# A change to a kernel

A Trainium2 kernel in Tile for eight cores. Each change is traced through the code before it is run; then its result is given, and at the end why.

## The inputs

From the reference program:

~~~python
D_MODEL = 1024
BATCH = 1
SEQ = 512
DEPTH = 2
D_MIX = 1024
MLA_HEADS = 8
QK_NOPE = 64
QK_ROPE = 32
QK_HEAD = QK_NOPE + QK_ROPE
V_HEAD = 64
Q_LORA = 384
KV_LORA = 256
MLA_WIDTH = MLA_HEADS * V_HEAD
ROPE_THETA = 10000.0
Q_BLOCK = 128
POOL_WINDOWS = (2, 4, 8, 16)
POOL_GROUPS = len(POOL_WINDOWS)
POOL_WIDTH = D_MIX - MLA_WIDTH
POOL_GROUP_DIM = POOL_WIDTH // POOL_GROUPS
D_IN = Q_LORA + KV_LORA + QK_ROPE + POOL_WIDTH
D_FF = 2816
EPS = 1e-6
kernel_name = "hybrid_mla_pool_macaron_encoder"
_drawn_inputs = setup_float32
def setup_float32(seed: int = 0) -> dict:
    key = jax.random.key(0)
    ks = jax.random.split(key, 20)
    f32 = jnp.float32
    def w(k, shape, fan_in):
        return jax.random.normal(k, shape, f32) * (fan_in ** -0.5)
    def gain(k, shape):
        return 1.0 + 0.02 * jax.random.normal(k, shape, f32)
    return {
        "x": jax.random.normal(ks[0], (BATCH, SEQ, D_MODEL), f32),
        "ffn1_norm": gain(ks[1], (DEPTH, D_MODEL)),
        "ffn1_w_gu": w(ks[2], (DEPTH, D_MODEL, 2 * D_FF), D_MODEL),
        "ffn1_w_down": w(ks[3], (DEPTH, D_FF, D_MODEL), D_FF),
        "mix_norm": gain(ks[4], (DEPTH, D_MODEL)),
        "w_in": w(ks[5], (DEPTH, D_MODEL, D_IN), D_MODEL),
        "q_lat_norm": gain(ks[6], (DEPTH, Q_LORA)),
        "kv_lat_norm": gain(ks[7], (DEPTH, KV_LORA)),
        "w_uq": w(ks[8], (DEPTH, Q_LORA, MLA_HEADS * QK_HEAD), Q_LORA),
        "w_uk": w(ks[9], (DEPTH, KV_LORA, MLA_HEADS * QK_NOPE), KV_LORA),
        "w_uv": w(ks[10], (DEPTH, KV_LORA, MLA_HEADS * V_HEAD), KV_LORA),
        "q_norm": gain(ks[11], (DEPTH, QK_HEAD)),
        "k_norm": gain(ks[12], (DEPTH, QK_HEAD)),
        "w_pool": w(ks[13], (DEPTH, POOL_GROUPS, POOL_GROUP_DIM, POOL_GROUP_DIM), POOL_GROUP_DIM),
        "pool_scale": gain(ks[14], (DEPTH, POOL_WIDTH)),
        "w_out": w(ks[15], (DEPTH, D_MIX, D_MODEL), D_MIX),
        "ffn2_norm": gain(ks[16], (DEPTH, D_MODEL)),
        "ffn2_w_gu": w(ks[17], (DEPTH, D_MODEL, 2 * D_FF), D_MODEL),
        "ffn2_w_down": w(ks[18], (DEPTH, D_FF, D_MODEL), D_FF),
    }
def setup_float32(seed=0):
    import zlib
    import numpy as np
    out = dict(_drawn_inputs(seed))
    spreads = {}
    factors = {'ffn1_norm': 4.879,
     'mix_norm': 3.926,
     'q_lat_norm': 8.0,
     'kv_lat_norm': 8.0,
     'q_norm': 8.0,
     'k_norm': 8.0,
     'pool_scale': 4.023,
     'ffn2_norm': 6.246}
    for name, (base, spread) in spreads.items():
        noise = np.random.default_rng([zlib.crc32(name.encode()), seed]).standard_normal(out[name].shape)
        drawn = base * np.exp(spread * noise) if base else spread * noise
        out[name] = __import__('jax').numpy.asarray(drawn.astype(out[name].dtype))
    for name, factor in factors.items():
        out[name] = (out[name] * factor).astype(out[name].dtype)
    return out
def setup_inputs():
    return {k: jnp.asarray(v).astype(jnp.bfloat16) for k, v in setup_float32(0).items()}
~~~

## The kernel

This version passes the check below. Parts that the changes do not touch are left out, as marked.

~~~python
import numpy as np
import ml_dtypes
import concourse.bass as bass
from concourse import mybir
ALL = ("core_a", "core_b", "hbm")
BF = mybir.dt.bfloat16
F32 = mybir.dt.float32
F16 = mybir.dt.float16
I32 = mybir.dt.int32
ACT = mybir.ActivationFunctionType
ALU = mybir.AluOpType
AX = mybir.AxisListType
GROUPS = [list(range(8))]
EPS = 1e-6
HID = 352
LAT = {"P": 0.2, "V": 0.13, "S": 0.2, "G": 0.15}
def input_shard_spec():
    return {
        "ffn1_w_down": (None, ALL, None),
        "ffn2_w_down": (None, ALL, None),
        "w_uq": (None, None, ALL),
        "w_uk": (None, None, ALL),
        "w_uv": (None, None, ALL),
        "w_pool": (None, ("core_a", "core_b"), None, "hbm"),
        "pool_scale": (None, ALL),
    }
def _rope_table():
    pos = np.arange(512, dtype=np.float32)
    inv = (10000.0 ** (-np.arange(0, 32, 2, dtype=np.float32) / 32)).astype(np.float32)
    ang = pos[:, None] * inv[None, :]
    c, s = np.cos(ang), np.sin(ang)
    tab = np.concatenate([c, c, -s, s], axis=1).astype(np.float32)
    return np.ascontiguousarray(tab.reshape(4, 128, 64).transpose(1, 0, 2))
def _band_table():
    out = np.zeros((8, 128, 5, 128), np.float32)
    for core in range(8):
        w = (2, 4, 8, 16)[core // 2]
        left, right = w // 2, w - 1 - w // 2
        full = np.zeros((512, 512), np.float32)
        for i in range(512):
            lo, hi = max(i - left, 0), min(i + right + 1, 512)
            full[lo:hi, i] = 1.0 / (hi - lo)
            full[i, i] -= 1.0
        blk = lambda a, b: full[a * 128 : a * 128 + 128, b * 128 : b * 128 + 128]
        out[core] = np.stack([blk(0, 0), blk(1, 1), blk(3, 3), blk(1, 0), blk(0, 1)], axis=1)
    return out.astype(ml_dtypes.bfloat16)
class Ev:
    def __init__(self):
        self.t = None
class Sched:
    def __init__(self):
        self.free = {"P": 0.0, "V": 0.0, "S": 0.0, "G": 0.0}
        self.threads = []
        self.n = 0
        self.prio = 0
    def spawn(self, gen, t, prio=None):
        ev = Ev()
        prio = self.prio if prio is None else prio
        self.n += 1
        self._next({"gen": gen, "prio": prio, "n": self.n, "ev": ev}, t, None)
        return ev
    def _next(self, th, t, eng):
        self.now = t + LAT.get(eng, 0.0)
        caller, self.prio = self.prio, th["prio"]
        now = self.now
        try:
            th["req"] = th["gen"].send(eng)
        except StopIteration:
            th["ev"].t = now
# ... lines 70 to 72 left out
        if isinstance(th["req"], tuple):
            th["req"], th["sp"] = {th["req"][0]: th["req"][1]}, th["req"][2] if len(th["req"]) > 2 else 0
        else:
            th["sp"] = th["req"].pop(None, 0) if isinstance(th["req"], dict) else 0
        same = eng == "P" and isinstance(th["req"], dict) and "P" in th["req"]
        th["t"] = t if same else self.now
        self.threads.append(th)
    def run(self):
        while self.threads:
            best = None
            for th in self.threads:
                r = th["req"]
                if isinstance(r, Ev):
                    if r.t is None:
                        continue
                    key = (max(th["t"], r.t), -1, 0, th["n"])
                    eng = None
                elif isinstance(r, float):
                    key, eng = (th["t"] + r, -1, 0, th["n"]), None
                else:
                    eng = min(r, key=lambda e: max(th["t"], self.free[e]) + r[e])
                    key = (max(th["t"], self.free[eng]), th["sp"], th["prio"], th["n"])
                if best is None or key < best[0]:
                    best = (key, th, eng)
            key, th, eng = best
            self.threads.remove(th)
            if eng is None:
                self._next(th, key[0], None)
            else:
                end = key[0] + th["req"][eng]
                self.free[eng] = end
                self._next(th, end, eng)
def kernel(tc, ins, outs):
    nc = tc.nc
# ... lines 107 to 111 left out
    sc = Sched()
    with (
        tc.sbuf_pool(name="const", bufs=1) as cp,
        tc.sbuf_pool(name="wts", bufs=1) as wp,
        tc.sbuf_pool(name="act", bufs=2) as ap,
        tc.sbuf_pool(name="st", bufs=2) as stp,
        tc.psum_pool(name="ps", bufs=1) as pp,
    ):
        def bank(tag, dtype=F32, shape=None):
            return pp.tile(shape or [128, 512], dtype, tag=tag, bufs=1, name="bk" + tag)
        ident = cp.tile([128, 128], BF, name="ident")
        s.dma_start(out=ident[:], in_=ident_d[:, :])
        xrow = [ap.tile([128, 1024], BF, tag=f"fin{j}", bufs=1, name=f"xrow{j}") for j in range(4)]
        sp.dma_start(out=xrow[0][:], in_=ins["x"][0, 0:128, :])
        gsrc = cp.tile([48, 128], BF, name="gsrc")
        for n, key in enumerate(("ffn1_norm", "mix_norm", "ffn2_norm")):
# ... lines 128 to 131 left out
        x0 = cp.tile([128, 4, 128], BF, name="x0")
        id16 = cp.tile([128, 128], F16, name="id16")
        id8 = cp.tile([128, 128], F16, name="id8")
        sel = cp.tile([128, 64], F16, name="sel")
        ones = cp.tile([128, 128], BF, name="ones")
        lones = cp.tile([128, 2], BF, name="lones")
        warm = cp.tile([128, 128], BF, name="warm")
        epsb = cp.tile([128, 1], F32, name="epsb")
        tabd = cp.tile([128, 2], F32, name="tabd")
        epsc = cp.tile([128, 2], F32, name="epsc")
        gains = cp.tile([128, 3, 2, 8], F32, name="gains")
        wgu = [wp.tile([128, 8, 2, 384], BF, name=f"wgu{i}") for i in range(3)]
        wdn = [wp.tile([128, 3, 1024], BF, name=f"wdn{i}") for i in range(3)]
# ... lines 145 to 159 left out
        def dn_dmas(f):
            l, key = f // 2, ("ffn1", "ffn2")[f % 2]
            dsrc = ins[key + "_w_down"][l]
            return [
                lambda t=t, k=k: sp.dma_start(out=wdn[f % 3][0:k, t, :], in_=dsrc[t * 128 : t * 128 + k, :])
                for t, k in ((0, 128), (1, 128), (2, 96))
            ]
        rope = cp.tile([128, 4, 64], F32, name="rope")
        band = cp.tile([128, 5, 128], BF, name="band")
        mixw = [{}, {}]
        win = wp.tile([128, 8, 1184], BF, name="win")
        def mix_dmas(l):
            m, o = mixw[l], []
            def tile(key, shape):
                m[key] = wp.tile(shape, BF, name=f"{key}_{l}")
                return m[key]
            def dma(dst, src, at=None):
                o.append((dst[0:1] if at is None else at, lambda: sp.dma_start(out=dst, in_=src)))
            wic = ins["w_in"][l].rearrange("(c p) n -> p c n", p=128)
            m["win"] = win
            uq, ukv = tile("uqb", [128, 3, 96]), tile("ukvb", [128, 2, 128])
            latg, qk = tile("latg", [128, 5]), tile("qkb", [128, 2, 96])
            pool, psb, wo = tile("pool", [128, 64]), tile("psb", [128, 1]), tile("out", [128, 1024])
            for c in range(8):
# ... lines 184 to 191 left out
            dma(psb[64:128, :], ins["pool_scale"][l].unsqueeze(1), psb[64:65, :])
            dma(qk[:, 0, :], ins["q_norm"][l].partition_broadcast(128), qk[0:1, 0, 0:1])
            dma(qk[:, 1, :], ins["k_norm"][l].partition_broadcast(128), qk[0:1, 1, 0:1])
            if l == 0:
                dma(rope[:], rope_d[:, :, :], rope[0:1, 0, 0:1])
# ... lines 197 to 205 left out
        def gate(*tiles):
            yield ("G", 0.1)
            for t in tiles:
                nc.gpsimd.memset(t, 0.0)
# ... lines 210 to 223 left out
        def loader():
            for t0, dt, groups in load_plan:
                if t0 > sc.now:
                    yield float(t0 - sc.now)
                for grp in groups:
                    if isinstance(grp, tuple):
                        grp[1].t = sc.now
                        continue
                    if isinstance(grp, Ev):
                        yield grp
                        continue
                    yield from gate(*[g[0] for g in grp])
                    for g in grp:
                        g[1]()
                    yield float(dt)
        def pairs(items, n):
            return [items[i : i + n] for i in range(0, len(items), n)]
        gud = lambda f: [(wgu[f % 3][0:1, cc * 2, h, 0:1], d) for (cc, h), d in zip(
            [(cc, h) for cc in range(4) for h in range(2)], gu_dmas(f))]
        dnd = lambda f: [(wdn[f % 3][0:1, t, 0:1], d) for t, d in enumerate(dn_dmas(f))]
        ffn0_done = Ev()
        on_dve = ((1, 0), (1, 1), (1, 2), (2, 0), (2, 1), (3, 0), (3, 1), (3, 2))
        pgo = [Ev(), Ev()]
        load_plan = [
            (8.0, 1.5, mix_dmas(0) + [("set", pgo[0])]),
# ... lines 249 to 253 left out
        def prep_mix(l):
            m = mixw[l]
            E = lambda dv, ds: {"V": dv, "S": ds}
            def ev(e, dst, src, scale=None):
                if e == "S":
                    s.activation(dst, src, ACT.Copy, scale=1.0 if scale is None else scale)
                elif scale is None:
                    v.tensor_copy(dst, src)
                else:
                    v.tensor_scalar(dst, src, scale, None, ALU.mult)
            lg = wp.tile([128, 5], F32, name=f"latgf{l}")
            ev((yield E(0.07, 0.2)), lg[:], m["latg"][:])
            m["uq"] = wp.tile([128, 3, 128], F16, name=f"wuq{l}")
            m["ukv"] = wp.tile([128, 2, 128], F16, name=f"wukv{l}")
# ... lines 268 to 273 left out
            m["ps"] = wp.tile([128, 1], F32, name=f"pscale{l}")
            ev((yield E(0.07, 0.2)), m["ps"][64:128, :], m["psb"][64:128, :])
            g = wp.tile([128, 2, 96], F32, name=f"qkg{l}")
            ev((yield E(0.15, 0.2)), g[:, 0, :], m["qkb"][:, 0, :], 1.0 / 16)
            ev((yield E(0.15, 0.2)), g[:, 1, :], m["qkb"][:, 1, :], float(np.sqrt(96.0)))
            tab = wp.tile([128, 4, 256], F32, name=f"qktab{l}")
# ... lines 280 to 290 left out
        def rsqrt(val, n, o):
            y = stp.tile([128, n], I32, tag=f"rs0_{n}", bufs=4, name="rs0")
            yield ("V", 0.08)
            v.tensor_scalar(y[:], val.bitcast(I32), -0.5, float(0x5F1FFFF9), ALU.mult, ALU.add)
            y = y[:].bitcast(F32)
            for it, (k0, k1) in enumerate(((-0.703952253, 0.703952253 * 2.38924456), (-0.5, 1.5))):
                a = stp.tile([128, n], F32, tag=f"rsa_{n}", bufs=4, name="rsa")
                b = stp.tile([128, n], F32, tag=f"rsb_{n}", bufs=4, name="rsb")
                y1 = stp.tile([128, n], F32, tag=f"rsy_{n}_{it}", bufs=4, name="rsy")
                yield ("V", 0.08)
                v.tensor_tensor(a[:], y, y, ALU.mult)
                yield ("V", 0.08)
                v.scalar_tensor_tensor(b[:], a[:], k0, val, ALU.mult, ALU.mult)
                yield ("V", 0.08)
                v.scalar_tensor_tensor(y1[:], b[:], k1, y, ALU.add, ALU.mult)
                y = y1[:]
            o[0] = y
        blocks = [
            [("aa", 0), ("pz", 0), ("la", 0)],
            [("ao", 0), ("xf", 1)],
            [("aa", 1), ("xf", 2), ("aa", 2), ("pz", 1), ("la", 1)],
            [("ao", 1), ("xf", 3)],
            [("aa", 3), ("fin", 0)],
        ]
        opened = {(k, j): Ev() for b in blocks for k in b for j in range(4)}
        cur = {"i": -1}
        def buffer(kind, j):
            if kind in ("aa", "ao"):
                return ap.tile([128, 8, 128], F16, tag="recv", bufs=8, name="recv")
            if kind == "xf":
                return ap.tile([128, 8, 128], F16, tag="xa", bufs=8, name="xa")
            if kind == "pz":
                return ap.tile([128, 8, 16], F16, tag=f"pz{j}", bufs=1, name="pz")
            if kind == "la":
                return ap.tile([128, 8, 96], F16, tag=f"la{j}", bufs=1, name="la")
            if j == 3:
                return wgu[1][0:64].rearrange("p c h n -> p (c h n)")[:, 0:2048].rearrange("p (R f) -> p R f", R=8)
            return ap.tile([128, 8, 128], BF, tag=f"fin{j}", bufs=1, name="fin")
        def open_block():
            cur["i"] += 1
            if cur["i"] == len(blocks):
                return
            keys = [(k, j) for k in blocks[cur["i"]] for j in range(4)]
            cur["buf"] = {key: buffer(key[0][0], key[1]) for key in keys}
            cur["cm"] = tc.collective(
                replica_groups=GROUPS, shared_outs=[b[:] for b in cur["buf"].values()], sems=len(keys)
            )
            cur["cc"] = cur["cm"].__enter__()
            cur["sem"] = dict(zip(keys, cur["cc"].sems))
            for key in keys:
                opened[key].t = sc.now
        def broadcast(key, src, out, **pat):
            yield opened[key]
            yield ("G", 0.1)
            dst = cur["buf"].pop(key)
            sem = cur["sem"][key]
            inc = cur["cc"].remote_dma_broadcast_einops(dst[:], src, remote_sem=sem, **pat)
            cur["cc"].wait_inc(sem, inc, acquire=[dst[:]])
            out.append(dst)
            if not cur["buf"]:
                cur["cm"].__exit__(None, None, None)
                open_block()
        def copy(e, dst, src, **kw):
            if e == "S":
                s.activation(dst, src, ACT.Copy, **kw)
            else:
                v.tensor_copy(dst, src)
        def eng(e):
            return v if e == "V" else nc.gpsimd
        def scaled(e, dst, src, scale):
            if e == "S":
                s.activation(dst, src, ACT.Copy, scale=scale)
            else:
                eng(e).tensor_scalar(dst, src, scale, None, ALU.mult)
        xT, xa = {}, {}
        tables = {}
        phases = {}
        for l in range(2):
            for kind in (1, 2):
                on = Ev()
                phases[("q", l, kind)] = {"on": on, "off": Ev(), "left": 6 if kind == 1 else 4}
            tables[l] = {"tanh": Ev(), "exp": Ev(), "nexp": 4, "nproj": 0, "exp_on": Ev(), "tanh_on": Ev()}
        def switch(after, func, ev):
            for e in after if isinstance(after, list) else [after]:
                yield e
            yield ("S", 1.35, -1)
            s.activation(tabd[:, 0:1], epsb[:], func)
            ev.t = sc.now
        def rnorm(j, kind, l, ps, o):
            if kind == 2 or (kind == 1 and j >= 2):
                ph = phases[("q", l, kind)]
                yield ph["on"]
                rt = stp.tile([128, 16], F32, tag="nrt", bufs=4, name="nrt")
                yield ("S", 0.2, -1)
                s.activation(rt[:], ps[:], ACT.Sqrt, scale=1.0 / 1024, bias=epsb[:])
                ph["left"] -= 1
                if ph["left"] == 0:
                    ph["off"].t = sc.now
                y = stp.tile([128, 16], F32, tag="nry", bufs=4, name="nry")
                yield ("V", 0.17, -2)
                v.reciprocal(y[:], rt[:])
                o[0] = y[:]
            else:
                val = stp.tile([128, 16], F32, tag="val", bufs=4, name="val")
                yield ("V", 0.08)
                v.tensor_scalar(val[:], ps[:], 1.0 / 1024, EPS, ALU.mult, ALU.add)
                yield from rsqrt(val[:], 16, o)
        def sumsq_rows(j, x, ps):
            sq = ap.tile([128, 8, 16], BF, tag=f"sq{j}", bufs=1, name="sq")
            yield ("S", 0.2, -2)
            s.activation(sq[:], x[:], ACT.Square)
            yield ("P", 0.2, -2)
            for c in range(8):
                pe.matmul(ps[:], lhsT=ones[:], rhs=sq[:, c, :], start=(c == 0), stop=(c == 7))
        def gain(kind, l):
            return gains[:, kind, l, :].unsqueeze(2).to_broadcast([128, 8, 16])
        def norm_gather(j, kind, l):
            x = xT[j]
            xg = ap.tile([128, 8, 16], F32, tag="xg", bufs=3, name="xg")
            def gained():
                yield gready
                yield ("V", 0.2)
                v.tensor_tensor(xg[:], x[:], gain(kind, l), ALU.mult)
            eg = sc.spawn(gained(), sc.now - 0.15)
            ps = bank(f"a{j}", F32, [128, 16])
            yield from sumsq_rows(j, x, ps)
            o = [None]
            yield from rnorm(j, kind, l, ps, o)
            yield eg
            xn = ap.tile([128, 8, 16], F16, tag=f"xn{j}", bufs=2, name="xn")
            yield ("V", 0.2)
            v.tensor_tensor(xn[:], xg[:], o[0].unsqueeze(1).to_broadcast([128, 8, 16]), ALU.mult)
            o = []
            yield from broadcast(
                (("xf", 2 * l + kind // 2), j), xn[:].rearrange("p c r -> p (c r)"), o, repeat="R p f -> S p R f"
            )
            dst = o[0]
            xa[j] = lambda c: dst[:, :, c * 16 : c * 16 + 16]
            yield 1.7
        def first_norm(j):
            xr = xrow[j]
            junk = ap.tile([128, 1024], BF, tag=f"part{j}", bufs=1, name="xjunk")
            ss = stp.tile([128, 1], F32, tag="xss", bufs=4, name="xss")
            yield ("S", 1.0)
            s.activation(junk[:], xr[:], ACT.Square, accum_out=ss[:])
            val = stp.tile([128, 1], F32, tag="xval", bufs=4, name="xval")
            yield ("V", 0.08)
            v.tensor_scalar(val[:], ss[:], 1.0 / 1024, EPS, ALU.mult, ALU.add)
            o = [None]
            yield from rsqrt(val[:], 1, o)
            xs = ap.tile([128, 8, 128], F16, tag="recv", bufs=8, name="xs")
            yield ("V", 0.35)
            v.tensor_scalar(xs[:].rearrange("p c d -> p (c d)"), xr[:], o[0], None, ALU.mult)
            pta, ptb = bank(f"a{j}", F16, [128, 5, 128]), bank(f"b{j}", F16, [128, 3, 128])
            dst = ap.tile([128, 8, 128], F16, tag="xa", bufs=8, name="xa")
# ... lines 446 to 448 left out
            def ev_v():
                yield ("V", 0.76, -1)
                v.tensor_tensor(
                    dst[:, 0:5, :], pta[:], g[:, 0:5].unsqueeze(2).to_broadcast([128, 5, 128]), ALU.mult
                )
            def ev_s():
                for c in range(3):
                    yield ("S", 0.25, -1)
                    s.activation(dst[:, 5 + c, :], ptb[:, c, :], ACT.Copy, scale=g[:, 5 + c : 6 + c])
            for lo, hi, ps, ev in ((0, 5, pta, ev_v), (5, 8, ptb, ev_s)):
                yield ("P", 0.1 * (hi - lo), -1)
                for c in range(lo, hi):
                    pe.transpose(ps[:, c - lo, :], xs[:, c, :], id16[:])
                evs.append(sc.spawn(ev(), sc.now))
            for e in evs:
                yield e
            xa[j] = lambda c: dst[:, c, :]
        def load_xT(j):
            pt = bank(f"b{j}", BF, [128, 128])
            yield ("P", 0.1)
            pe.transpose(pt[:], x0[:, j, :], ident[:])
            t = ap.tile([128, 8, 16], F32, tag=f"xT{j}", bufs=2, name="xT")
            yield ("V", 0.2)
            v.tensor_copy(t[:], pt[:].rearrange("p (r c) -> p c r", c=8))
            xT[j] = t
        def evac_reduce(key, j, mm, dur, idm, pr, last=False, on_pe=True):
            part = ap.tile([128, 8, 8, 16], F16, tag=f"part{j}", bufs=1, name="part")
            evs = []
            def evac(ps, hf, eng):
                e = yield (eng or {"S": 0.48, "V": 0.6})
                src = ps[:].rearrange("p c (S r) -> p S c r", r=16)
                copy(e, part[:, :, hf * 4 : hf * 4 + 4, :], src)
            for hf in range(2):
                ps = bank(("a", "b")[hf] + str(j), F32, [128, 4, 128])
                yield ("P", dur * 4, pr)
                for c in range(4):
                    mm(ps[:, c, :], hf * 4 + c)
                evs.append(sc.spawn(evac(ps, hf, None), sc.now))
            yield evs[0]
            yield evs[1]
            if key[0] == "ao":
                done = tables[key[1]]
                done["nproj"] += 1
                if done["nproj"] >= 2 and done["nexp"] == 0 and done["exp"].t is None:
                    done["exp"].t = sc.now
            o = []
            yield from broadcast((key, j), part[:].rearrange("p S c r -> p S (c r)"), o, rearrange="R p S f -> S p R f")
            recv = o[0]
            arrive = sc.now + 1.85
            if j not in xT:
                yield from load_xT(j)
            yield float(max(0.0, arrive - sc.now))
            if on_pe:
                red = bank(f"a{j}", F32, [128, 128])
                yield ("P", 0.53, -1)
                for r in range(8):
                    pe.matmul(red[:], lhsT=idm[:], rhs=recv[:, r, :], start=(r == 0), stop=(r == 7))
            else:
                red = ap.tile([128, 128], F32, tag="red", bufs=2, name="red")
                yield ("V", 1.14)
                v.tensor_reduce(red[:], recv[:].rearrange("p R f -> p f R"), AX.X, ALU.add)
            k = 8.0 if idm is id8 and not on_pe else 1.0
            yield ("V", 0.2, -2)
            rv = red[:].rearrange("p (c r) -> p c r", c=8)
            if last:
                xo = ap.tile([128, 16, 8], BF, tag=f"xo{j}", bufs=1, name="xo")
# ... lines 515 to 517 left out
            xn = ap.tile([128, 8, 16], F32, tag=f"xT{j}", bufs=2, name="xT")
            v.scalar_tensor_tensor(xn[:], rv, k, xT[j][:], ALU.mult, ALU.add)
            xT[j] = xn
        def ffn(f, j, last=False):
            pr = 10 + 10 * f
            w, x = wgu[f % 3], xa[j]
            ba, bb = bank(f"a{j}", F32, [128, 2, 2, 128]), bank(f"b{j}", F32, [128, 2, 1, 128])
            th = ap.tile([128, 3, 128], F32, tag="th", bufs=2, name="th")
            sg = ap.tile([128, 3, 128], F32, tag="sg", bufs=3, name="sg")
            h = ap.tile([128, 3, 128], F16, tag=f"h{j}", bufs=1, name="h")
            def silu(t0, t1, ps):
                n = t1 - t0
                if f % 2 == 1:
                    yield tables[f // 2]["tanh_on"]
                yield ("S", 0.05 + 0.105 * n)
                s.activation(th[:, t0:t1], ps[:, 0], ACT.Tanh, scale=0.5)
                if f % 2 == 0 and j == 3 and t1 == 3:
                    tables[f // 2]["tanh"].t = sc.now
                yield ("V", 0.06 + 0.135 * n)
                v.scalar_tensor_tensor(sg[:, t0:t1], th[:, t0:t1], 1.0, ps[:, 0], ALU.add, ALU.mult)
                yield ("V", 0.06 + 0.135 * n)
                v.scalar_tensor_tensor(h[:, t0:t1], sg[:, t0:t1], 1.0 / 32, ps[:, 1], ALU.mult, ALU.mult)
            evs = []
            for t in range(3):
                for hh in range(2):
                    ps = ba[:, hh, t, :] if t < 2 else bb[:, hh, 0, :]
                    yield ("P", 0.53, pr)
                    for c in range(8):
# ... lines 546 to 552 left out
                if t == 1:
                    evs.append(sc.spawn(silu(0, 2, ba), sc.now))
                if t == 2:
                    evs.append(sc.spawn(silu(2, 3, bb), sc.now))
            yield evs[0]
            yield evs[1]
            if f == 0 and j == 3:
                ffn0_done.t = sc.now
            def mm(ps, c):
                for t in range(3):
                    k = 128 if t < 2 else 96
                    pe.matmul(
                        ps,
                        lhsT=wdn[f % 3][0:k, t, c * 128 : c * 128 + 128],
                        rhs=h[0:k, t, :],
                        start=(t == 0),
                        stop=(t == 2),
                    )
            yield from evac_reduce(("aa", f), j, mm, 0.2, id8, pr - 5, last, on_pe=(f, j) not in on_dve)
        heads = {
            "prow": wp.tile([128, 4, 128], F16, name="prow"),
            "qkT": wp.tile([128, 2, 4, 128], F16, name="qkT"),
            "vb": wp.tile([128, 4, 66], F16, name="vb"),
            "qk": wp.tile([128, 4, 2, 97], F16, name="qk"),
        }
        nc.gpsimd.memset(heads["qkT"][96:97, 1, :, :], -1.0)
        nc.gpsimd.memset(heads["vb"][:, :, 64:65], 1.0)
        mx = []
        for l in range(2):
            d = {"front": [Ev() for _ in range(4)], "prow_ev": [Ev() for _ in range(4)]}
            d["ay"] = [ap.tile([128, 128], F16, tag=f"ay{j}", bufs=2, name="ay") for j in range(4)]
            d.update(heads)
            mx.append(d)
        def pool(l, j):
            m, d = mixw[l], mx[l]
            prow, ay = d["prow"], d["ay"][j]
            for jj in range(max(0, j - 1), min(4, j + 2)):
                yield d["prow_ev"][jj]
            pm = bank(f"a{j}", F32, [128, 128])
            terms = [(j, 0 if j == 0 else (2 if j == 3 else 1))]
            if j < 3:
                terms.append((j + 1, 3))
# ... lines 595 to 599 left out
            mxd = ap.tile([128, 128], F16, tag="mxd", bufs=4, name="mxd")
            yield ("S", 0.16)
            s.activation(mxd[:], pm[:], ACT.Copy)
            py = bank(f"a{j}", F32, [128, 128])
            yield ("P", 0.07, 3)
            pe.matmul(py[64:128, :], lhsT=m["pool"][:], rhs=mxd[:], start=True, stop=True)
            yield ("S", 0.25)
            s.activation(ay[64:128, :], py[64:128, :], ACT.Copy, scale=m["ps"][64:128, :])
        def front(l, j):
            m, d, x = mixw[l], mx[l], xT[j]
            win = m["win"]
            lsq = ap.tile([128, 5, 128], BF, tag="lsq", bufs=2, name="lsq")
            lat = ap.tile([128, 6, 128], F16, tag="lat", bufs=2, name="lat")
            pr = 18 + 20 * l
            hi = -3 if j == 3 else -1
            rn = [None]
            pss = bank(f"a{j}", F32, [128, 16])
            def norm():
                yield from sumsq_rows(j, x, pss)
                yield from rnorm(j, 1, l, pss, rn)
            xg = ap.tile([128, 8, 16], F16, tag=f"xn{j}", bufs=2, name="xg16")
            e = yield ({"V": 0.2, "G": 0.7} if j < 3 else ("V", 0.2, -3))
            eng(e).tensor_tensor(xg[:], x[:], gain(1, l), ALU.mult)
            en = sc.spawn(norm(), sc.now - 0.33)
            def z(ps, n0):
                for c in range(8):
                    pe.matmul(ps, lhsT=win[:, c, n0 : n0 + 128], rhs=xg[:, c, :], start=(c == 0), stop=(c == 7))
            def prow():
                yield en
                za = bank(f"a{j}", F32, [128, 4, 16])
                for g in range(4):
                    yield ("P", 0.2, pr + 3)
                    z(za[:, g, :], 672 + 128 * g)
                zs = ap.tile([128, 4, 2, 16], F16, tag=f"zs{j}", bufs=1, name="zs")
                yield ("V", 0.2)
                v.tensor_tensor(
                    zs[:],
                    za[:].unsqueeze(2).to_broadcast([128, 4, 2, 16]),
                    rn[0].unsqueeze(1).unsqueeze(1).to_broadcast([128, 4, 2, 16]),
                    ALU.mult,
                )
# ... lines 641 to 654 left out
            for t in range(6):
                yield ("P", 0.2, pr - 3 if j < 3 else -1)
                z(zb[:, t, :], 128 * t if t < 5 else 544)
            lb = ap.tile([128, 6, 16], F16, tag=f"lb{j}", bufs=1, name="lb")
            yield en
            yield ("V", 0.17, -2)
            v.tensor_tensor(lb[:], zb[:], rn[0].unsqueeze(1).to_broadcast([128, 6, 16]), ALU.mult)
            ep = sc.spawn(prow(), sc.now)
            o = []
            yield from broadcast((("la", l), j), lb[:].rearrange("p t r -> p (t r)"), o, repeat="R p f -> S p R f")
# ... lines 665 to 668 left out
            def squares():
                e = yield ({"V": 0.41, "S": 0.62, "G": 1.7} if j < 3 else {"V": 0.41, "S": 0.62, None: hi})
                o = lsq[:].rearrange("p t (R r) -> p t R r", R=8)
                if e != "S":
                    eng(e).tensor_tensor(o, rows(la, 5), rows(la, 5), ALU.mult)
                else:
                    s.activation(o, rows(la, 5), ACT.Square)
            e = yield ({"V": 0.27, "G": 1.1} if j < 3 else ("V", 0.27, hi))
            eng(e).tensor_copy(lat[:].rearrange("p t (R r) -> p t R r", R=8), rows(la, 6))
            sqd = sc.spawn(squares(), sc.now - 0.4)
            ph = bank(f"b{j}", F32, [128, 322])
            yield ("P", 0.45, 1)
            for t in range(3):
                pe.matmul(ph[:, 0:128], lhsT=lat[:, t, :], rhs=m["uq"][:, t, :], start=(t == 0), stop=(t == 2))
            for t in range(2):
                pe.matmul(ph[:, 192:320], lhsT=lat[:, 3 + t, :], rhs=m["ukv"][:, t, :], start=(t == 0), stop=(t == 1))
            pe.matmul(ph[:, 128:192], lhsT=lat[:, 5, :], rhs=sel[:], start=True, stop=True)
            yield sqd
            yield ("P", 0.1, 1)
            for o, a, n in ((321, 0, 3), (320, 3, 2)):
                for t in range(n):
                    pe.matmul(
                        ph[:, o : o + 1],
                        lhsT=lsq[:, a + t, :],
                        rhs=lones[:, o - 320 : o - 319],
# ... lines 694 to 696 left out
            kv = ap.tile([128, 322], F32, tag="kv", bufs=4, name="kv")
            yield ("S", 0.33, hi)
            s.activation(kv[:], ph[:], ACT.Copy)
            ss = stp.tile([128, 4], F32, tag="ss", bufs=4, name="ss")
            tq = ap.tile([128, 256], F32, tag="tq", bufs=4, name="tq")
            def sumsq(col, lo, hi):
                junk = ap.tile([128, 96], BF, tag="junk", bufs=4, name="junk")
                yield ("S", 0.25, hi)
                s.activation(junk[:, 0 : hi - lo], kv[:, lo:hi], ACT.Square, accum_out=ss[:, col : col + 1])
            def gainrope():
                e = yield ("V", 0.34, hi)
                eng(e).tensor_tensor(tq[:], kv[:, 0:256], m["tab"][:, j, :], ALU.mult)
                pv = tq[:, 64:192].rearrange("p (a b) -> p a b", a=2)
                e = yield ("V", 0.14, hi)
                eng(e).tensor_tensor(pv[:, :, 0:32], pv[:, :, 0:32], pv[:, :, 32:64], ALU.add)
            eq = [sc.spawn(sumsq(*a), sc.now) for a in ((1, 128, 160), (2, 192, 256), (0, 0, 96))]
            val = stp.tile([128, 4], F32, tag="val3", bufs=4, name="val3")
            t1, t0 = val[:, 1:2], val[:, 3:4]
            tt = stp.tile([128, 1], F32, tag="tt", bufs=4, name="tt")
            yield ("V", 0.08, hi)
            v.tensor_tensor(val[:, 1:4:2], kv[:, 320:322], epsc[:], ALU.add)
            eg = sc.spawn(gainrope(), sc.now)
            for e in eq:
                yield e
            yield ("V", 0.08, hi)
            v.scalar_tensor_tensor(tt[:], ss[:, 1:2], t1, ss[:, 2:3], ALU.mult, ALU.add)
            yield ("V", 0.08, hi)
            v.scalar_tensor_tensor(val[:, 0:1], t0, EPS, ss[:, 0:1], ALU.mult, ALU.add)
            yield ("V", 0.08, hi)
            v.scalar_tensor_tensor(val[:, 2:3], t1, 96.0 * EPS, tt[:], ALU.mult, ALU.add)
            hq = phases[("q", l, 1)]
            yield hq["on"]
            rt = stp.tile([128, 3], F32, tag="hrt", bufs=4, name="hrt")
            yield ("S", 0.2, hi)
            s.activation(rt[:], val[:, 0:3], ACT.Sqrt)
            hq["left"] -= 1
            if hq["left"] == 0:
                hq["off"].t = sc.now
            r = stp.tile([128, 3], F32, tag="hry", bufs=4, name="hry")
            yield ("V", 0.08, hi)
            v.reciprocal(r[:], rt[:])
            qk = d["qk"]
            yield eg
            def kscale():
                e = yield ("V", 0.2, hi)
                eng(e).tensor_scalar(qk[:, j, 1, 64:96], tq[:, 128:160], rt[:, 1:2], r[:, 2:3], ALU.mult, ALU.mult)
            ek = sc.spawn(kscale(), sc.now)
            def vscale():
                e = yield {"S": 0.24, "V": 0.17, "G": 0.7, None: hi + 1}
                scaled(e, d["vb"][:, j, 0:64], kv[:, 256:320], r[:, 1:2])
            def qscale():
                yield ("V", 0.1, hi)
                v.tensor_scalar(qk[:, j, 0, 0:96], tq[:, 0:96], r[:, 0:1], None, ALU.mult)
            eqs = sc.spawn(qscale(), sc.now)
            e = yield {"S": 0.24, "V": 0.15, None: hi}
            scaled(e, qk[:, j, 1, 0:64], tq[:, 192:256], r[:, 2:3])
            evv = sc.spawn(vscale(), sc.now)
            yield ek
            yield eqs
            pt = bank(f"b{j}", F16, [96, 2, 128])
            yield ("P", 0.14, 1)
            for i in range(2):
                pe.transpose(pt[:, i, :], qk[:, j, i, 0:96], id16[:])
            e = yield {"S": 0.25, "V": 0.25, None: hi}
            copy(e, d["qkT"][0:96, :, j, :], pt[:])
            yield evv
            yield ep
        def attend(l, j):
            m, d = mixw[l], mx[l]
            qk, qkT, vb, prow = d["qk"], d["qkT"], d["vb"], d["prow"]
            qT, kT = qkT[:, 0, :, :], qkT[:, 1, :, :]
            ay = d["ay"][j]
            ps = bank(f"a{j}", F32, [128, 512])
            yield ("P", 0.27, 2)
            pe.matmul(ps[:], lhsT=qT[0:96, j, :], rhs=kT[0:96, :, :], start=True, stop=True)
            yield ("V", 0.6)
            v.tensor_reduce(qk[:, j, 0, 96:97], ps[:], AX.X, ALU.max)
            pt = bank(f"a{j}", F16, [97, 128])
            yield ("P", 0.07, 1)
            pe.transpose(pt[:], qk[:, j, 0, :], id16[:])
            yield ("V", 0.1)
            v.tensor_copy(qT[96:97, j, :], pt[96:97, :])
            st = bank(f"b{j}", F32, [128, 4, 128])
            yield ("P", 0.27, 1)
            for t in range(4):
                pe.matmul(st[:, t, :], lhsT=kT[0:97, t, :], rhs=qT[0:97, j, :], start=True, stop=True)
            tb = tables[l]
            yield tb["exp_on"]
            pT = ap.tile([128, 4, 128], F16, tag=f"pT{j}", bufs=1, name="pT")
            yield ("S", 0.48)
            s.activation(pT[:], st[:], ACT.Exp, scale=16.0)
            tb["nexp"] -= 1
            po = bank(f"a{j}", F32, [128, 65])
            yield ("P", 0.15, 1)
            for t in range(4):
                pe.matmul(po[:], lhsT=pT[:, t, :], rhs=vb[:, t, 0:65], start=(t == 0), stop=(t == 3))
            rc = stp.tile([128, 1], F32, tag="rc", bufs=4, name="rc")
            yield ("V", 0.07)
            v.reciprocal(rc[:], po[:, 64:65])
            av = ap.tile([128, 64], F16, tag="av", bufs=4, name="av")
            yield ("V", 0.12)
            v.tensor_scalar(av[:], po[:, 0:64], rc[:], None, ALU.mult)
            pa = bank(f"a{j}", F16, [64, 128])
            yield ("P", 0.07, 1)
            pe.transpose(pa[:], av[:], id16[:])
            yield ("V", 0.12)
            v.tensor_copy(ay[0:64, :], pa[:])
            def mm(dst, c):
                pe.matmul(dst, lhsT=m["out"][:, c * 128 : c * 128 + 128], rhs=ay[:], start=True, stop=True)
            yield from evac_reduce(("ao", l), j, mm, 0.07, id16, 4)
        gready = Ev()
        def consts():
            yield ("V", 0.1)
            v.memset(ones[:], 1.0)
            v.memset(warm[:], 1.0)
            v.memset(epsb[:], EPS)
            v.memset(lones[:, 0:1], 1.0 / 256)
            v.memset(lones[:, 1:2], 0.25)
# ... lines 815 to 829 left out
        def chunk(j):
            for l in range(2):
                if l == 0:
                    yield from first_norm(j)
                else:
                    yield from norm_gather(j, 0, l)
                stage[(2 * l, j)].t = sc.now
                yield from ffn(2 * l, j)
                yield from front(l, j)
                mx[l]["front"][j].t = sc.now
                if j < 3:
                    yield from pool(l, j)
                for e in mx[l]["front"]:
                    yield e
                yield from attend(l, j)
# ... lines 845 to 849 left out
            xf = xo[:].rearrange("p r c -> p (r c)")
            m, n = (2, 64) if j == 3 else (1, 128)
            pt = bank(f"a{j}", BF, [n, m, 128])
            yield ("P", 0.1)
            for i in range(m):
                pe.transpose(pt[:, i, :], xf[:, i::m], ident[:])
            xr = ap.tile([n, m * 128], BF, tag=f"xr{j}", bufs=1, name="xr")
# ... lines 857 to 866 left out
        for f in range(4):
            for j in range(4):
                stage[(f, j)] = Ev()
        for l in range(2):
            for j in range(4):
                stage[("x", l, j)] = Ev()
        def keep_warm(begin, end, tag="b0", n=400):
            if begin is not None:
                yield begin
            ps = bank(tag, F32, [128, 128])
            for _ in range(n):
                if end is not None and end.t is not None:
                    return
                yield ("P", 0.1, 99)
                if end is None or end.t is None:
                    pe.matmul(ps[:], lhsT=warm[:], rhs=warm[:], start=True, stop=True)
        def late(gen, t):
            yield t
            yield from gen
        ET = mybir.EngineType
        with tc.manual_schedule(engines={ET.PE, ET.Activation, ET.DVE, ET.Pool}):
            sc.spawn(consts(), 0.0, 0)
            prepped = [sc.spawn(late(prep_mix(l), pgo[l]), 0.0, 9) for l in range(2)]
            for j in range(4):
                sc.spawn(chunk(j), (0.3, 5.8, 8.6, 9.6)[j], j)
            sc.spawn(keep_warm(gready, None, "b3", 22), 0.0, 99)
            for l in range(2):
                sc.spawn(keep_warm(stage[("x", l, 0)], stage[(2 * l + 1, 0)]), 0.0, 99)
            sc.spawn(loader(), 0.0, 9)
            for l in range(2):
                tb, q1, q2 = tables[l], phases[("q", l, 1)], phases[("q", l, 2)]
                sc.spawn(switch(tb["tanh"], ACT.Sqrt, q1["on"]), 0.0, 9)
                sc.spawn(switch(mx[l]["front"], ACT.Exp, tb["exp_on"]), 0.0, 9)
                sc.spawn(switch(tb["exp"], ACT.Sqrt, q2["on"]), 0.0, 9)
                sc.spawn(switch(q2["off"], ACT.Tanh, tb["tanh_on"]), 0.0, 9)
            sc.now = 0.0
            open_block()
            sc.run()
~~~

## The check

Each version is built for the chip and then run in the instruction-level simulator with its race detector on. The run must end, and the outputs must be finite and agree with the reference within bounds. A version can fail by a data race, a semaphore race, a deadlock, NaN or inf, wrong values, a read of memory that it has not written, or a refusal by the build. The simulator fills memory that was never written with NaN and refuses most reads of bytes that still belong to an earlier tile. Tile gives a tile its slot at its first write; tiles of one tag take their slots in the order in which the code first writes them, while other ready work may be reordered; a deadlock over slots is found when the kernel is built.

## Change 1, to the kernel above

~~~diff
--- before.py
+++ after.py
@@ -374,21 +374,24 @@
             for e in after if isinstance(after, list) else [after]:
                 yield e
             yield ("S", 1.35, -1)
-            s.activation(tabd[:, 0:1], epsb[:], func)
+            if func is None:
+                s.preload_act_table_set("natural_log_exp_and_others")
+            else:
+                s.activation(tabd[:, 0:1], epsb[:], func)
             ev.t = sc.now
         def rnorm(j, kind, l, ps, o):
             if kind == 2 or (kind == 1 and j >= 2):
                 ph = phases[("q", l, kind)]
-                yield ph["on"]
+                yield phases[("q", l, 1)]["on"]
                 rt = stp.tile([128, 16], F32, tag="nrt", bufs=4, name="nrt")
-                yield ("S", 0.2, -1)
-                s.activation(rt[:], ps[:], ACT.Sqrt, scale=1.0 / 1024, bias=epsb[:])
+                yield ("S", 0.36, -2)
+                s.activation(rt[:], ps[:], ACT.Ln, scale=1.0 / 1024, bias=epsb[:])
                 ph["left"] -= 1
+                y = stp.tile([128, 16], F32, tag="nry", bufs=4, name="nry")
+                yield ("S", 0.16, -2)
+                s.activation(y[:], rt[:], ACT.Exp, scale=-0.5)
                 if ph["left"] == 0:
                     ph["off"].t = sc.now
-                y = stp.tile([128, 16], F32, tag="nry", bufs=4, name="nry")
-                yield ("V", 0.17, -2)
-                v.reciprocal(y[:], rt[:])
                 o[0] = y[:]
             else:
                 val = stp.tile([128, 16], F32, tag="val", bufs=4, name="val")
@@ -486,11 +489,6 @@
                 evs.append(sc.spawn(evac(ps, hf, None), sc.now))
             yield evs[0]
             yield evs[1]
-            if key[0] == "ao":
-                done = tables[key[1]]
-                done["nproj"] += 1
-                if done["nproj"] >= 2 and done["nexp"] == 0 and done["exp"].t is None:
-                    done["exp"].t = sc.now
             o = []
             yield from broadcast((key, j), part[:].rearrange("p S c r -> p S (c r)"), o, rearrange="R p S f -> S p R f")
             recv = o[0]
@@ -726,20 +724,19 @@
             v.scalar_tensor_tensor(val[:, 2:3], t1, 96.0 * EPS, tt[:], ALU.mult, ALU.add)
             hq = phases[("q", l, 1)]
             yield hq["on"]
-            rt = stp.tile([128, 3], F32, tag="hrt", bufs=4, name="hrt")
-            yield ("S", 0.2, hi)
-            s.activation(rt[:], val[:, 0:3], ACT.Sqrt)
-            hq["left"] -= 1
-            if hq["left"] == 0:
-                hq["off"].t = sc.now
+            rt = stp.tile([128, 4], F32, tag="hrt", bufs=4, name="hrt")
+            yield ("S", 0.32, hi)
+            s.activation(rt[:, 0:3], val[:, 0:3], ACT.Ln)
             r = stp.tile([128, 3], F32, tag="hry", bufs=4, name="hry")
-            yield ("V", 0.08, hi)
-            v.reciprocal(r[:], rt[:])
+            yield ("S", 0.1, hi)
+            s.activation(r[:], rt[:, 0:3], ACT.Exp, scale=-0.5)
+            yield ("S", 0.1, hi)
+            s.activation(rt[:, 3:4], rt[:, 1:2], ACT.Exp, scale=0.5)
             qk = d["qk"]
             yield eg
             def kscale():
                 e = yield ("V", 0.2, hi)
-                eng(e).tensor_scalar(qk[:, j, 1, 64:96], tq[:, 128:160], rt[:, 1:2], r[:, 2:3], ALU.mult, ALU.mult)
+                eng(e).tensor_scalar(qk[:, j, 1, 64:96], tq[:, 128:160], rt[:, 3:4], r[:, 2:3], ALU.mult, ALU.mult)
             ek = sc.spawn(kscale(), sc.now)
             def vscale():
                 e = yield {"S": 0.24, "V": 0.17, "G": 0.7, None: hi + 1}
@@ -781,11 +778,10 @@
             for t in range(4):
                 pe.matmul(st[:, t, :], lhsT=kT[0:97, t, :], rhs=qT[0:97, j, :], start=True, stop=True)
             tb = tables[l]
-            yield tb["exp_on"]
+            yield phases[("q", l, 1)]["on"]
             pT = ap.tile([128, 4, 128], F16, tag=f"pT{j}", bufs=1, name="pT")
             yield ("S", 0.48)
             s.activation(pT[:], st[:], ACT.Exp, scale=16.0)
-            tb["nexp"] -= 1
             po = bank(f"a{j}", F32, [128, 65])
             yield ("P", 0.15, 1)
             for t in range(4):
@@ -895,9 +891,7 @@
             sc.spawn(loader(), 0.0, 9)
             for l in range(2):
                 tb, q1, q2 = tables[l], phases[("q", l, 1)], phases[("q", l, 2)]
-                sc.spawn(switch(tb["tanh"], ACT.Sqrt, q1["on"]), 0.0, 9)
-                sc.spawn(switch(mx[l]["front"], ACT.Exp, tb["exp_on"]), 0.0, 9)
-                sc.spawn(switch(tb["exp"], ACT.Sqrt, q2["on"]), 0.0, 9)
+                sc.spawn(switch(tb["tanh"], None, q1["on"]), 0.0, 9)
                 sc.spawn(switch(q2["off"], ACT.Tanh, tb["tanh_on"]), 0.0, 9)
             sc.now = 0.0
             open_block()
~~~

### Trace

1. The hunks, in order.
 - `switch`: with `func is None` it calls `s.preload_act_table_set("natural_log_exp_and_others")`; otherwise it writes `tabd[:, 0:1]` as before.
 - `rnorm`: waits on the kind 1 event for both kinds. `rt` (tag `nrt`) comes from Ln, and `y` (tag `nry`) from Exp on ScalarE instead of a VectorE reciprocal. The `left == 0` test moves after the Exp.
 - `evac_reduce`: the `nproj`/`exp` bookkeeping goes.
 - `front`: `hrt` becomes [128, 4], with Ln into columns 0:3, `r` by Exp, and column 3 by Exp with scale 0.5. The `hq["left"]` lines go, and `kscale` reads `rt[:, 3:4]`.
 - `attend`: waits on kind 1 `on`, and the `nexp` decrement goes.
 - Spawns: the `exp_on` and `q2["on"]` switches go.

2. Does any thread now wait on an event that nobody sets? The removed spawns set `tb["exp_on"]` and `q2["on"]`. The printed waiters were `attend` and `rnorm` kind 2, and both now wait on `phases[("q", l, 1)]["on"]`. That is set by `switch(tb["tanh"], None, q1["on"])`, and `tanh` is set in `silu` for even f, j = 3, t1 = 3. For l = 0 that is f = 0, for l = 1 it is f = 2. Neither needs `q1["on"]` of its own layer: chunk 3 enters f = 0 through `first_norm` and f = 2 through `norm_gather(j, 0, l)`, where kind 0 takes the `rsqrt` branch. The wait is satisfiable.

3. Counters. Kind 1 starts at `left` = 6 and now gets only two decrements (j = 2, 3), ending at 4, so `q1["off"]` stays unset. The printed spawns wait only on `q2["off"]`. Kind 2 starts at 4 and is decremented once per chunk: 4, 3, 2, 1, 0. The call itself lies in the left-out part of `chunk`; four chunks match the unchanged 4. `q2["off"]` is set and `tanh_on` follows, so `ffn(1, j)` goes on.

4. Can `off` be set too early? Chunk A decrements to 1 and yields for its Exp; chunk B decrements to 0; A resumes, sees 0 and sets `off` before B's Exp is issued. The Tanh switch may then land between B's Ln and B's Exp. Does B's Exp run with a missing table? The Trainium skill's ScalarE page says a compiler pass puts a load before every activation that needs one. A wrong order therefore costs a load, not a value. B also sets `off.t` again, by which time the switch may have used it; nothing counts it. This stays a cost in time.

5. Values in `rnorm`. Before: 1/sqrt(ps/1024 + eps). After: rt = ln(ps/1024 + eps), y = exp(-0.5 · rt), which is the same quantity. The argument is a positive mean square plus `EPS`, so Ln is finite. `epsb` is still the bias, written in `consts` by `v.memset(epsb[:], EPS)`. `ps` is the same [128, 16] fp32 bank read by ScalarE, a legal PSUM reader. Both outputs are fp32 in SBUF.

6. Values in `front`. `r` = exp(-0.5 ln val) replaces 1/sqrt(val). `kscale` formerly multiplied by `rt[:, 1:2]` = sqrt(val[1]); now column 3 holds exp(0.5 · ln val[1]), the same number. Are any old readers of `rt` as a square root left? `vscale` uses `r[:, 1:2]`, `qscale` `r[:, 0:1]`, and the k scaling `r[:, 2:3]`. None reads `rt`. All three `val` columns are sums of squares with positive epsilon terms, so none is zero or negative.

7. Written bytes and ordering of `hrt`. Ln writes 0:3, Exp reads 0:3 into `r`, Exp reads column 1 and writes column 3, `kscale` on VectorE reads column 3. Each read follows its write in emission order. These are consecutive dependent ScalarE instructions, where the skill's VectorE page warns that a same-engine read after write needs a semaphore; the Tile framework tracks these accesses and supplies the waits inside `manual_schedule`. Both pointer scalars of `kscale` are fp32. `kscale` is spawned after the column 3 Exp has been emitted.

8. Slots of `nrt`, `nry` and `hrt`, four each. Kind 1 writes `nry` twice per layer, kind 2 four times. Could a fifth `nry` be emitted before the first is released? Kind 1 readers are `lb` and `zs`; `front` ends with `yield ep`, and each `attend` waits for all four fronts, so those readers are emitted before any kind 2 write. Kind 2 readers are the `xn` products, one per chunk before its ffn. The next kind 1 write waits for `tanh` of chunk 3 in f = 2, after all four. At most four are live. An `hrt` tile is first written once per chunk per layer, and chunk j's next one lies beyond all fronts. It closes too.

9. Does freeing kind 2 from the exp phase overload another tag? `xg` has 3 buffers and is released by the `xn` product. Formerly chunks held `xg` until `q2["on"]`; now they hold it less. `th` has 2 and `sg` 3. Now chunks 0, 1 and 2 may reach `silu` in f = 1 and wait at `tanh_on` until chunk 3's rnorm. At release the ScalarE requests tie in time and sort by priority j: 0a 0 to 0.26, 0b to 0.415, 1a to 0.675, 1b to 0.83, then 2a at 0.83, needing slot 0 of `th`. Its last reader is `sg` of 0b: VectorE runs 0a's from 0.46 to 0.79, then 0b's at 0.79, emitted before 2a. Should VectorE be busy, 2a waits for a VectorE instruction whose ScalarE input (0b) is already ahead of 2a, so no cycle forms by itself. `sg` would need four live chunks, and chunk 3 still has a broadcast and its matmuls ahead of it.

10. Collective blocks. `xf` 1 shares its block with `ao` 0, and each chunk broadcasts `xf` only after reducing its own `ao`. The next block opens when all eight are popped, so all `recv` reads of `ao` 0 are emitted. Its eight `recv` tiles find `aa` 0 and `ao` 0 released. The order between chunks may change, but it is one program for all cores and one semaphore per key.

11. PSUM. Banks `a{j}`/`b{j}` are used by chunk j in its own order. `keep_warm` holds `b0` from stage ("x", l, 0) to stage (2l+1, 0), between which `norm_gather` uses `a0`, and it tests `end` again before each matmul. An earlier end shortens it only.

12. Table set. The skill names `natural_log_exp_and_others` as holding exp and ln; Copy is filler in every set. Whether Square is in it is not said, but a needed load is inserted. The preload call is a builder method the skill does not describe; the name matches the set name. It writes no tile.

13. Weighing. No wait loses its setter, the algebra is equal, and the new column is written before its reader. The riskiest new access is `rt[:, 3:4]` in `kscale`, closed by `s.activation(rt[:, 3:4], rt[:, 1:2], ACT.Exp, scale=0.5)`. Residual risk: a slot cycle through `th` or `sg` under the new interleaving, or the builder refusing the preload. The forecast is a pass.

Verdict before the run: it passes the check (chance of passing: 80 in 100).

### Result

The version deadlocked.

~~~text
concourse.bass_interp.DeadlockException: Deadlock detected!
Tile xg_1853 (needed by I-1862, InstTensorTensor from kernel.py::416) is waiting for a slot of tag 'xg' (without tag= or offset=, a tile's tag is its name) of pool 'act' (bufs=3); all of that tag's slots are held by xg_1792, xg_1803, xg_1827.
If the tiles on a line above must be live at the same time, raise bufs= for their tag or give some of them another tag.
Core 0, ins I-1873, InstTensorTensor from kernel.py::425 deadlocked waiting for instruction I-1862, InstTensorTensor from kernel.py::416 to start in instruction I-1873
Core 0, ins I-1883, InstRemoteDMABroadcastHostgenTriggerAnt from kernel.py::347 deadlocked waiting for instruction I-1873, InstTensorTensor from kernel.py::425 to complete in instruction I-1883
Core 0, ins I-1884, InstRemoteWaitInc from kernel.py::348 deadlocked waiting for instruction I-1883, InstRemoteDMABroadcastHostgenTriggerAnt from kernel.py::347 to complete in instruction I-1884
Core 0, ins I-1899, InstTensorTensor from kernel.py::425 deadlocked waiting for instruction I-1873, InstTensorTensor from kernel.py::425 to start in instruction I-1899
Core 0, ins I-1906, InstRemoteDMABroadcastHostgenTriggerAnt from kernel.py::347 deadlocked waiting for instruction I-1899, InstTensorTensor from kernel.py::425 to complete in instruction I-1906
Core 0, ins I-1906, InstRemoteDMABroadcastHostgenTriggerAnt from kernel.py::347 deadlocked waiting for instruction I-1884, InstRemoteWaitInc from kernel.py::348 to start in instruction I-1906
Core 0, ins I-1907, InstRemoteWaitInc from kernel.py::348 deadlocked waiting for instruction I-1906, InstRemoteDMABroadcastHostgenTriggerAnt from kernel.py::347 to complete in instruction I-1907
Core 0, ins I-1918, InstTensorTensor from kernel.py::425 deadlocked waiting for instruction I-1899, InstTensorTensor from kernel.py::425 to start in instruction I-1918
[cut]
~~~

## Trying a fix

The message says that I-1862, the gain product on `xg_1853`, waits for a slot of `xg`, whose three are held by `xg_1792`, `xg_1803` and `xg_1827`. I-1873, an `xn` product at line 425, stands behind I-1862 on VectorE; its broadcast I-1883 and the products I-1899 and I-1918 follow. So four chunks emit `gained` before the first `xn`, which alone frees a slot. Likely this is kind 2 of layer 0: change 1 drops the `exp_on` and `q2["on"]` switches that spaced the chunks, and puts 0.36 and 0.16 on ScalarE between gain and `xn`. Step 9 took the shorter hold for granted. The repair needs a slot per chunk. `pT{j}` offers one: 1024 bytes against 512, idle from `attend`'s `po` matmuls until the next `attend`. A fourth `xg` buffer would cost SBUF space.

~~~diff
--- before.py
+++ after.py
@@ -410,5 +410,5 @@
         def norm_gather(j, kind, l):
             x = xT[j]
-            xg = ap.tile([128, 8, 16], F32, tag="xg", bufs=3, name="xg")
+            xg = ap.tile([128, 8, 16], F32, tag=f"pT{j}", bufs=1, name="xg")
             def gained():
                 yield gready
~~~

Each chunk now owns its slot. Its sequence is `pT`, `po` matmuls, `xg` and `xn` of kind 2, then `xg` and `xn` of kind 0, then the next `pT`; each reader is emitted before the next writer, so no chunk waits for another. The largest tile of the tag stays 1024 bytes, and SBUF use falls. What remains is a hidden second cycle through `th` (two slots) or `sg` (three) when `tanh_on` releases the chunks, or a refusal of the table preload. Chance of passing: 80 in 100.

The patched version passed the check.

The run confirms that a slot per chunk removes the build's deadlock and shows no second fault; the patched version was not run on a chip. It cures the fault and keeps the change. It gives up only overlap within a chunk between `xg` and `pT`. `bufs=4` on `xg` would also give each chunk a slot, since a chunk holds at most one `xg` tile at a time. The call of `norm_gather` for kind 2 is in left-out lines of `chunk`, so its place in the sequence given above is inferred. "that spaced the chunks" is not shown: each event released all its waiters together. "Likely" kind 2 is untested.

## Why change 1 failed

A tile takes its slot at its first write and gives it back after its last reader. VectorE work starts in emitted order, so a write that waits for a slot must not stand ahead of the product that frees it.

`gained` is spawned before `rnorm`, so no event of the norm holds its write back. Before the change, modelled timing alone put a product ahead of the fourth `gained`.

If the block is kind 2, the modelled norm chain grew: Sqrt plus reciprocal is 0.2 + 0.2 + 0.17 + 0.13 = 0.70, and Ln plus Exp is 0.36 + 0.2 + 0.16 + 0.2 = 0.92, engine waits and event waits left out. Dropping the wait on `q2["on"]` acts the other way, as step 9 saw, because it can only let the norm begin earlier. The exact emission order is not run by hand, so which of the changed waits and durations put the fourth write first is not shown.

On a chip. The build stops while the instructions are being ordered, so no program exists and nothing reaches a chip.

The trace in hindsight. Step 9 went wrong. It reached the `xg` tag and closed it with "now they hold it less". It assumed that a shorter hold means fewer holders. The needed count was how many `gained` writes can precede the first `xn` product on VectorE. The step also never compared the old and new modelled delays of `rnorm`.

Step 8 had the number: it stated that at most four `nry` are live before their `xn` products, and those same products release `xg`. It checked only tags with four slots.

Step 9's argument on `th` and `sg` was for tags the message does not name. Its tie order is not run by hand, but the patched version leaves both tags alone and passes. Step 13 named a slot cycle as residual risk, but through `th` or `sg`, not `xg`.

To carry over. When a change alters waits or modelled durations that decide whether a tile's write or an earlier tile's releasing reader is emitted first in a manual order, compare the tag's `bufs` with the number of chunks that can emit the write first. If only timing kept that number down, the old pass does not carry over.
